# A change to a kernel

A Trainium2 kernel in Tile. Each change is traced through the code before it is run; then its result is given, and at the end why.

## The inputs

From the reference program:

~~~python
D_MODEL = 1024
BATCH = 1
SEQ = 256
DEPTH = 1
HEAD_DIM = 64
SCALE = HEAD_DIM ** -0.5
NEG_INF = -1e30
EPS = 1e-6
A_GROUPS = ((128, 1), (512, 4), (2048, 16))
A_HEADS_PER_GROUP = 4
A_HEADS = A_HEADS_PER_GROUP * len(A_GROUPS)
A_WIDTH = A_HEADS * HEAD_DIM
A_OUT = A_HEADS_PER_GROUP * HEAD_DIM
A_BLOCK = max(w // d for w, d in A_GROUPS)
LRU_WIDTH = D_MODEL // 2
LRU_BLOCKS = 8
LRU_BLOCK_DIM = LRU_WIDTH // LRU_BLOCKS
CONV_WIDTH = 4
LRU_C = 8.0
C_HEADS = 8
C_WIDTH = C_HEADS * HEAD_DIM
MOBA_BLOCK = 256
MOBA_TOPK = 3
MOBA_Q_CHUNK = 32
REL_BUCKETS = 32
REL_MAX_DIST = 2048
REL_HEADS = A_HEADS + C_HEADS
FFN_HIDDEN = -(-8 * D_MODEL // (3 * 256)) * 256
IN_SIZES = (A_WIDTH, A_WIDTH, A_WIDTH, LRU_WIDTH, LRU_WIDTH, C_WIDTH, C_WIDTH, C_WIDTH, 3 * D_MODEL)
IN_COLS = sum(IN_SIZES)
DEPTH_2 = 2
ROPE_THETA = 10000.0
Q_BLOCK = 128
A_HEADS_2 = 8
A_KV_HEADS = 2
A_WINDOW = 128
B_HEADS = 4
IDX_HEADS = 4
IDX_DIM = 64
IDX_TOPK_MAX = 256
C_HEADS_2 = 4
C_NOPE = 64
def setup_inputs(seed=0):
    out = dict(first_inputs(seed))
    for name, value in second_inputs(seed + 1).items():
        if name != "x":
            out[name + "_2"] = value
    return out
def setup_inputs(seed=0):
    import zlib
    import numpy as np
    out = dict(_drawn_inputs(seed))
    spreads = {}
    factors = {'lru_ba': 8.0,
     'lru_bx': 6.514,
     'attn_sinks_2': 5.63,
     'c_q_norm_g_2': 4.216,
     'c_kv_norm_g_2': 8.0}
    for name, (base, spread) in spreads.items():
        noise = np.random.default_rng([zlib.crc32(name.encode()), seed]).standard_normal(out[name].shape)
        drawn = base * np.exp(spread * noise) if base else spread * noise
        out[name] = jnp.asarray(drawn.astype(out[name].dtype))
    for name, factor in factors.items():
        out[name] = (out[name] * factor).astype(out[name].dtype)
    return out
~~~

## The kernel

This version passes the check below. Parts that the changes do not touch are left out, as marked.

~~~python
import math
from contextlib import ExitStack
import numpy as np
import concourse.bass as bass
import concourse.tile as tile
from concourse import mybir
F32 = mybir.dt.float32
F32R = mybir.dt.float32r
BF16 = mybir.dt.bfloat16
I32 = mybir.dt.int32
AF = mybir.ActivationFunctionType
ALU = mybir.AluOpType
AX = mybir.AxisListType
P = 128
S = 256
NT = 2
D = 1024
KT = 8
HD = 64
UNIT = 2048
# ... lines 21 to 27 left out
SLOTS = 64
C_COS, C_SIN, C_COSR, C_SINR, C_MC, C_MA, C_TRI, C_IOTA, C_G, C_T4, C_SEL, C_END = np.cumsum(
    [0, 128, 128, 64, 64, 256, 128, 128, SLOTS, 4, 16, 16]).tolist()
class Weights:
    def __init__(self, nc, dram, pool, slots):
        self.nc, self.dram = nc, dram
        self.plan, self.raws, self.ready, self.used, self.kept, self.off = [], [], [], [], [], 0
        self.free = {"raw": [], "hi": [], "lo": []}
# ... lines 36 to 41 stand in the diff
    def _slot(self, kind, phase):
        for own in (phase, None):
            for s in self.free[kind]:
                if s[2] == own:
                    return s
        return None
    def _tile(self, kind, dt, slot):
        self.free[kind].remove(slot)
        return slot[0].tile([P, UNIT], dt, tag=slot[1], name=kind, bufs=1)
    def _load(self):
        slot = self._slot("raw", self.plan[0][0])
# ... lines 53 to 56 left out
        raw = self._tile("raw", F32, slot)
# ... lines 58 to 63 left out
        phase, a, b, raw, rslot, off = self.raws[0]
# ... lines 65 to 69 left out
        hi, lo = self._tile("hi", F32R, sl[0]), self._tile("lo", F32R, sl[1])
# ... lines 71 to 87 left out
    def take(self, n=1, keep=False):
        for sl in self.used:
            self.free["hi"].append(sl[0])
            self.free["lo"].append(sl[1])
        self.used = []
        self.fill()
        u = [self.ready.pop(0) for _ in range(n)]
        if keep:
            self.kept += [r[2] for r in u]
        else:
            self.used = [r[2] for r in u]
        return [r[:2] for r in u]
    def release(self):
        self.used, self.kept = self.used + self.kept, []
class Net:
    def __init__(self, tc, ctx, ins):
        self.tc, self.nc, self.ins = tc, tc.nc, ins
        nc = self.nc
        self.V, self.A = nc.vector, nc.scalar
        self.cp, self.sp, self.xp = self.pool(ctx, "cp"), self.pool(ctx, "sp"), self.pool(ctx, "xp")
# ... lines 108 to 110 left out
        self.wt = Weights(nc, ins["W"], wp, {"raw": 3, "hi": 3, "lo": 3})
        self.ident = self.cp.tile([P, P], F32, name="ident")
        self.cst = self.cp.tile([P, C_END], F32, name="cst")
    def pool(self, ctx, name, bufs=1):
        return ctx.enter_context(self.tc.tile_pool(name=name, bufs=bufs, reuse_waits="tile"))
    def state(self, tag):
        return self.xp.tile([P, D], F32, tag=tag, name=tag, bufs=NT)
    def small(self, name, n, dt=F32, bufs=6):
        return self.sp.tile([P, n], dt, tag=f"{name}", name=name, bufs=bufs)
    def bank(self, kind):
        return self.pp.tile([P, 512], F32, tag=kind, name=f"ps_{kind}", bufs={"a": 3, "o": 1, "d": 4}[kind])
    def mm(self, o, lhsT, rhs, start, stop):
        self.nc.tensor.matmul(o, lhsT, rhs, start=start, stop=stop, skip_group_check=True)
    def mm3(self, o, xh, xl, wh, wl, start, stop):
        self.mm(o, xh, wh, start, False)
        self.mm(o, xh, wl, False, False)
        self.mm(o, xl, wh, False, stop)
    def split(self, h, l, src, scale=None):
        if scale is None:
            self.A.activation(h, src, AF.Copy)
            self.V.tensor_tensor(out=l, in0=src, in1=h.bitcast(F32), op=ALU.subtract)
        else:
            self.A.activation(h, src, AF.Copy, scale=scale)
            self.V.scalar_tensor_tensor(out=l, in0=src, scalar=scale, in1=h.bitcast(F32), op0=ALU.mult,
                                        op1=ALU.subtract)
    def rsqrt(self, v, n=1):
        V = self.V
        y, t = self.small("ry", n), self.small("rt", n)
        h = self.small("rh", n, I32)
        V.tensor_scalar(out=h, in0=v.bitcast(I32), scalar1=1, scalar2=None, op0=ALU.logical_shift_right)
        V.tensor_scalar(out=y.bitcast(I32), in0=h, scalar1=-1.0, scalar2=float(RSQRT_SEED), op0=ALU.mult, op1=ALU.add)
        for _ in range(3):
            if n == 1:
                V.scalar_tensor_tensor(out=t, in0=y, scalar=y, in1=v, op0=ALU.mult, op1=ALU.mult)
            else:
                V.tensor_tensor(out=t, in0=y, in1=y, op=ALU.mult)
                V.tensor_tensor(out=t, in0=t, in1=v, op=ALU.mult)
            V.tensor_scalar(out=t, in0=t, scalar1=-0.5, scalar2=1.5, op0=ALU.mult, op1=ALU.add)
            V.tensor_tensor(out=y, in0=y, in1=t, op=ALU.mult)
        return y
    def transposes(self, srcs):
        ps = self.bank("a")
        for i, s in enumerate(srcs):
            self.nc.tensor.transpose(ps[:s.shape[1], i * P:(i + 1) * P], s, self.ident)
        return ps
    def split_T(self, x, hl, t, ks=(0, 1), scale=None):
# ... lines 157 to 160 left out
        V = self.V
# ... lines 162 to 166 left out
        V.tensor_scalar(out=v[:, 0:1], in0=s[:, 0:1], scalar1=1.0 / D, scalar2=1e-6, op0=ALU.mult, op1=ALU.add)
        V.scalar_tensor_tensor(out=v[:, 1:2], in0=s[:, 1:2], scalar=1.0 / D, in1=v[:, 0:1], op0=ALU.mult, op1=ALU.add)
# ... lines 169 to 174 left out
def tsl(t):
    return slice(t * P, (t + 1) * P)
def flat(t):
    return t.rearrange("p a b -> p (a b)")
def body(tc, ins, out):
    with ExitStack() as ctx:
        N = Net(tc, ctx, ins)
        x = [N.state("x") for _ in range(NT)]
        for t in range(NT):
            for n in range(2):
                ns = slice(n * 512, n * 512 + 512)
                N.nc.sync.dma_start(x[t][:, ns], ins["x"][tsl(t), ns])
        N.nc.scalar.dma_start(N.ident, ins["ident"])
# ... lines 188 to 193 stand in the diff
def plan(wt):
    for w in (512,) * 6 + (256,):
        wt.want("z", (4, w), (4, w))
    wt.want("z", *[(4, 512)] * 4, (4, 512), (4, 512))
    wt.want("z", *[(4, 512)] * 6)
    wt.want("z", *[(4, 512)] * 4, (2, 1024))
# ... lines 200 to 213 left out
    tc, nc, V, A, ins, wt, mm = N.tc, N.nc, N.V, N.A, N.ins, N.wt, N.mm
# ... lines 215 to 217 left out
        tp = N.pool(ctx, "tp1", 2)
        def a4(name, dt=F32):
            return ap.tile([P, 1024], dt, tag="a4", name=name)
        def a44(name, dt=F32):
            return a4(name, dt).rearrange("p (a b) -> p a b", a=4)
        g = a4("gmix")
        nc.scalar.dma_start(g, ins["g_mix"].partition_broadcast(P))
        small = bp.tile([P, 32], F32, name="small")
# ... lines 226 to 232 left out
        xT = ([a44("xTh", F32R) for _ in range(2)], [a44("xTl", F32R) for _ in range(2)])
        for t in range(NT):
            N.rms_T(x[t], a4("sq"), g, a4("hn"), xT, t)
        xh, xl = xT
# ... lines 237 to 252 left out
        cc, cn, y, q, q2 = (bp.tile([P, 4], F32, name=f"sp{i}") for i in range(5))
        V.tensor_scalar(out=q, in0=lam, scalar1=-1.0, scalar2=None, op0=ALU.mult)
        V.tensor_tensor(out=y, in0=lam, in1=q, op=ALU.max)
        V.tensor_scalar(out=cn, in0=q, scalar1=0.0, scalar2=None, op0=ALU.max)
        A.activation(y, y, AF.Exp, scale=-1.0)
        V.tensor_scalar(out=q, in0=y, scalar1=2.0, scalar2=None, op0=ALU.add)
        V.reciprocal(q, q)
        V.tensor_tensor(out=q, in0=q, in1=y, op=ALU.mult)
        V.tensor_tensor(out=q2, in0=q, in1=q, op=ALU.mult)
        V.tensor_scalar(out=y, in0=q2, scalar1=1.0 / 19.0, scalar2=1.0 / 17.0, op0=ALU.mult, op1=ALU.add)
# ... lines 263 to 265 left out
        V.tensor_tensor(out=y, in0=y, in1=q, op=ALU.mult)
        V.scalar_tensor_tensor(out=y, in0=y, scalar=2.0, in1=cn, op0=ALU.mult, op1=ALU.add)
        V.tensor_scalar(out=cc, in0=y, scalar1=-LAM_C, scalar2=None, op0=ALU.mult)
        V.tensor_scalar(out=cn, in0=y, scalar1=LAM_C, scalar2=None, op0=ALU.mult)
# ... lines 270 to 291 left out
        pss = formB(512)
        for i in range(2):
            A.activation(xpad[:, 2 * i:2 * i + 2, 3:259], pss[i].rearrange("p (a b) -> p a b", a=2), AF.Copy)
        pss = formB(512)
# ... lines 296 to 299 left out
        dst = [(qa, i) for i in range(6)] + [(ka, i) for i in range(6)]
# ... lines 301 to 330 left out
        V.tensor_tensor(out=ig, in0=ig, in1=flat(xc), op=ALU.mult)
# ... lines 332 to 337 left out
        V.scalar_tensor_tensor(out=r_, in0=r_, scalar=1.0, in1=th, op0=ALU.add, op1=ALU.mult)
        A.activation(r_, r_, AF.Sqrt)
        V.tensor_tensor(out=ig, in0=ig, in1=r_, op=ALU.mult)
# ... lines 341 to 343 left out
        V.tensor_tensor(out=th, in0=th, in1=ge, op=ALU.mult)
# ... lines 345 to 348 left out
            PT = tp.tile([P, n, 384], F32, tag="PT", name="PT", bufs=2, padded_shape=[P, 3, 384])
            for t in range(NT):
                nk = P * (t + 1)
                lg = tp.tile([P, n, 256], F32, tag="lg", name="lg", bufs=2, padded_shape=[P, 3, 256])
# ... lines 353 to 381 left out
        mix = [N.state("m") for _ in range(NT)]
# ... lines 383 to 428 left out
        qc, kc = a4("qc"), a4("kc")
# ... lines 430 to 433 left out
        pss = formA(512)
# ... lines 435 to 438 left out
        for hp in range(4):
# ... lines 440 to 448 left out
        (wh, wl), = wt.take()
# ... lines 450 to 458 left out
def ffn_block1(N, x, mix):
    nc, V, A, ins, wt = N.nc, N.V, N.A, N.ins, N.wt
    with ExitStack() as ctx:
        ap = N.pool(ctx, "ap2", 11)
        hp = N.pool(ctx, "hp2", 2)
        ep = N.pool(ctx, "ep2")
        wt.add(ep, "f", {"raw": 1, "hi": 2, "lo": 2})
        def a4(name, dt=F32):
            return ap.tile([P, 1024], dt, tag="a4", name=name)
# ... lines 468 to 489 left out
        acc = [[N.bank("d") for _ in range(2)] for _ in range(NT)]
# ... lines 491 to 499 left out
            hf = hp.tile([P, 2, 256], F32, tag="hf", name="hf", bufs=2)
            h = [hp.tile([P, 2, 256], F32R, tag=n, name=n, bufs=3) for n in ("hh", "hl")]
# ... lines 502 to 533 left out
        for d in downs:
            down(*d)
        wt.release()
        for t in range(NT):
            for n in range(2):
                ns = slice(n * 512, n * 512 + 512)
# ... lines 540 to 546 stand in the diff
    V.memset(N.ones, 1.0)
    N.wr = cp.tile([P, KT, 32], F32, name="wr")
    nc.gpsimd.dma_start(N.wr, ins["wr"])
    N.rbias = cp.tile([P, 16], F32, name="rbias")
    nc.gpsimd.dma_start(N.rbias, ins["rbias"].partition_broadcast(P))
    N.ma = cp.tile([P, 256], F32, name="ma")
# ... lines 553 to 566 stand in the diff
            return a4(name, dt).rearrange("p (a b) -> p a b", a=4)
        def k2(name, dt=F32):
            return tp.tile([P, 512], dt, tag="k2", name=name, bufs=4)
        sink = tp.tile([P, 8], F32, name="sink", bufs=1)
        nc.gpsimd.dma_start(sink, ins["sinks"][l].partition_broadcast(P))
        nsink = tp.tile([P, 8], F32, name="nsink", bufs=1)
        V.tensor_scalar(out=nsink, in0=sink, scalar1=-1.0, scalar2=None, op0=ALU.mult)
        cg = tp.tile([P, 384], F32, name="cg", bufs=1)
        nc.gpsimd.dma_start(cg, ins["cg"][l].partition_broadcast(P))
# ... lines 576 to 582 stand in the diff
            pss = [N.bank("d") for _ in range(NT)]
            w = wt.take(2)
            for t in range(NT):
                for k in range(KT):
                    wh, wl = w[k // 4]
                    N.mm3(pss[t][:, :width], xT[0][k // 4][:, k % 4, tsl(t)], xT[1][k // 4][:, k % 4, tsl(t)],
                          wh[:, k % 4, :], wl[:, k % 4, :], k == 0, k == KT - 1)
            return pss
# ... lines 591 to 607 left out
        def four_T(r, dst, t):
            ps = N.transposes([r[:, i * P:(i + 1) * P] for i in range(4)])
            nc.any.tensor_copy(dst[:, :, tsl(t)], ps.rearrange("p (a b) -> p a b", a=4))
        def heads(r, n):
            return r.rearrange("p (h d) -> p h d", d=HD)[:, 0:n, :]
        def doubled(r):
            return r[:, 256:512].rearrange("p (k r d) -> p k r d", k=2, r=2)
        vv = tp.tile([P, NT, 448], F32, name="vv", bufs=1)
        iw = tp.tile([P, NT, 4], F32, name="iw", bufs=1)
        kc = a4("kc").rearrange("p (t c) -> p t c", t=2)
        F0, F2, F3, QC, KC = (a44(n) for n in ("F0", "F2", "F3", "QC", "KC"))
        pss = proj(484)
        for t in range(NT):
            ps = pss[t]
            A.activation(vv[:, t, 128:192], ps[:, 384:448], AF.Copy)
            A.activation(iw[:, t, :], ps[:, 448:452], AF.Copy, scale=1.0 / 16.0)
            r = k2("r")
            rope(ps[:, 0:384], t, 6, HD, C_COS, C_SIN, [(heads(r, 4), 0, 4, 1), (doubled(r), 4, 6, 2)])
# ... lines 626 to 633 stand in the diff
                r0 = (h % 2) * HD
                ps = N.bank("a")
                mm(ps[:, :nk], F0[r0:r0 + HD, h // 2, tsl(t)], F0[r0:r0 + HD, 2, :nk], True, True)
                rl = k2("rl")
                A.activation(rl[:, :nk], ps[:, :nk], AF.Relu)
                if h == 0:
                    V.tensor_scalar(out=acc[:, :nk], in0=rl[:, :nk], scalar1=iw[:, t, 0:1], scalar2=None, op0=ALU.mult)
                else:
                    V.scalar_tensor_tensor(out=acc[:, :nk], in0=rl[:, :nk], scalar=iw[:, t, h:h + 1], in1=acc[:, :nk],
                                           op0=ALU.mult, op1=ALU.add)
            V.tensor_tensor(out=acc[:, :nk], in0=acc[:, :nk], in1=mc[:, 256 - nk:], op=ALU.add)
            for _ in range(8):
                m8 = N.small("m8", 8)
                V.max(out=m8, in_=acc[:, :nk])
# ... lines 648 to 772 stand in the diff
        ns = slice(n * 512, n * 512 + 512)
        N.V.scalar_tensor_tensor(out=z[:, ns], in0=x[:, ns], scalar=ALPHA, in1=ps[n], op0=ALU.mult, op1=ALU.add,
                                 accum_out=s[:, n:n + 1])
    return s
def layer_norm(N, z, s, ln, sq, done=None):
    V, A = N.V, N.A
    m, v = N.small("zm", 1), N.small("rv", 2)
    V.tensor_scalar(out=m, in0=s[:, 0:1], scalar1=s[:, 1:2], scalar2=-1.0 / D, op0=ALU.add, op1=ALU.mult)
    A.activation(sq, z, AF.Square, bias=m, accum_out=v[:, 0:1])
    V.tensor_scalar(out=v[:, 1:2], in0=v[:, 0:1], scalar1=1.0 / D, scalar2=1e-5, op0=ALU.mult, op1=ALU.add)
    r = N.rsqrt(v[:, 1:2])
    for n in range(2):
        ns = slice(n * 512, n * 512 + 512)
        V.scalar_tensor_tensor(out=z[:, ns], in0=z[:, ns], scalar=m, in1=ln[0][:, ns], op0=ALU.add, op1=ALU.mult)
        V.scalar_tensor_tensor(out=z[:, ns], in0=z[:, ns], scalar=r, in1=ln[1][:, ns], op0=ALU.mult, op1=ALU.add)
        if done is not None:
# ... lines 789 to 899 stand in the diff
                               for g in range(4)])
            rs = slice(t * SLOTS, (t + 1) * SLOTS)
            nc.any.tensor_copy(flat(PT)[rs, :], ps[rs, :])
        base = wt.offset_next()
        y = []
        pend = []
        def down(e, h, w, ya):
            for j in range(2):
                for n in range(2):
                    ns = slice(n * 512, n * 512 + 512)
# ... lines 910 to 916 stand in the diff
                y.append(hl)
        for e in range(16):
            g = e // 4
            if e % 4 == 0:
                ya = [N.bank("d") for _ in range(2)]
            pu = N.bank("a")
            for u in range(2):
# ... lines 924 to 937 stand in the diff
            pm, pt = [], []
# ... lines 939 to 945 stand in the diff
                rs = slice(t * SLOTS, (t + 1) * SLOTS)
                V.tensor_copy(p_[rs, P:2 * P], ps[rs, :P])
                pm.append(p_[:, SLOTS:P])
                pt.append(p_[rs, P:2 * P])
            ps = N.bank("a")
            for t in range(NT):
# ... lines 952 to 960 left out
            ya = [N.bank("d") for _ in range(2)]
            for i in range(4):
                o = base + (g * 4 + i) * 3 * UNIT
                pu = N.bank("a")
                for q in range(4):
                    w = a4("ow")
# ... lines 967 to 983 stand in the diff
                V.tensor_copy(yo[:, n * 512:n * 512 + 512], ya[n])
            for t in range(NT):
                for n in range(2):
                    ns = slice(n * 512, n * 512 + 512)
                    ps = N.bank("d")
                    mm(ps, pt[t], yo[t * SLOTS:(t + 1) * SLOTS, ns], True, True)
                    V.tensor_tensor(out=z[t][:, ns], in0=z[t][:, ns], in1=ps, op=ALU.add)
        z = [N.state("x") for _ in range(NT)]
        sums = []
# ... lines 993 to 1064 left out
    qa, ka, va, xb, gb, qc, kc, vc, gates = np.split(z, np.cumsum([768, 768, 768, 512, 512, 512, 512, 512])[:8].tolist(), 1)
# ... lines 1066 to 1087 left out
        kv = ukv[l].reshape(128, 4, 128)
# ... lines 1089 to 1096 left out
    wr = np.zeros((P, KT, 32), np.float32)
# ... lines 1098 to 1115 left out
    heads = [g * 4 + j for j in range(4) for g in range(3)] + list(range(12, 20))
    kind = np.zeros((4, 20), np.float32)
# ... lines 1118 to 1129 left out
    arrays, ins = {}, {}
# ... lines 1131 to 1133 left out
        ins[name] = nc.dram_tensor(f"in_{name}_dram", a.shape, mybir.dt.from_np(a.dtype), kind="ExternalInput").ap()
# ... lines 1135 to 1139 left out
~~~

## The check

Each version is built for the chip and then run in the instruction-level simulator with its race detector on. The run must end, and the outputs must be finite and agree with the reference within bounds. A version can fail by a data race, a semaphore race, a deadlock, NaN or inf, wrong values, a read of memory that it has not written, or a refusal by the build. The simulator fills memory that was never written with NaN and refuses most reads of bytes that still belong to an earlier tile. Tile gives a tile its slot at its first write; tiles of one tag take their slots in the order in which the code first writes them, while other ready work may be reordered; a deadlock over slots is found when the kernel is built.

## Change 1, to the kernel above

~~~diff
--- before.py
+++ after.py
@@ -36,6 +36,8 @@
         self.add(pool, None, slots)
     def want(self, phase, *shapes):
         self.plan += [(phase, a, b) for a, b in shapes]
+    def own(self, kind, slot):
+        self.free[kind].append(slot)
     def add(self, pool, phase, slots):
         for kind, n in slots.items():
             self.free[kind] += [(pool, f"{kind}{i}_{phase}", phase) for i in range(n)]
@@ -188,6 +190,7 @@
         plan(N.wt)
         mix = mix_block1(N, x)
         ffn_block1(N, x, mix)
+        N.rp = N.pool(ctx, "rp")
         block2_consts(N)
         for l in range(2):
             x = block2(N, x, l, out if l == 1 else None)
@@ -540,7 +543,7 @@
                 V.tensor_tensor(out=x[t][:, ns], in0=acc[t][n], in1=x[t][:, ns], op=ALU.add)
             N.rms_T(x[t], mix[t], gl, x[t], None, t)
 def block2_consts(N):
-    nc, V, ins, cp, cst = N.nc, N.V, N.ins, N.cp, N.cst
+    nc, V, ins, cp, cst = N.nc, N.V, N.ins, N.rp, N.cst
     N.tri = cp.tile([P, P], BF16, name="tri")
     V.tensor_copy(N.tri, cst[:, C_TRI:C_TRI + P])
     N.ones = cp.tile([P, P], BF16, name="ones")
@@ -553,14 +556,15 @@
     V.tensor_copy(N.ma[:, 0:P], cst[:, C_MA:C_MA + P])
     V.tensor_copy(N.ma[:, P:256], cst[:, C_MC + P:C_MC + 256])
 def block2(N, x, l, out):
-    x1 = mixer(N, x, l)
-    return experts(N, x1, l, out)
+    x1, info = mixer(N, x, l)
+    return experts(N, x1, info, l, out)
 def mixer(N, x, l):
     nc, V, A, ins, wt, cst, mm = N.nc, N.V, N.A, N.ins, N.wt, N.cst, N.mm
     mc = cst[:, C_MC:C_MC + 256]
     with ExitStack() as ctx:
-        ap = N.pool(ctx, "ap3", 15)
+        ap = N.pool(ctx, "ap3", 11)
         tp = N.pool(ctx, "tp3", 2)
+        ep = N.pool(ctx, "ep3")
         def a4(name, dt=F32):
             return ap.tile([P, 1024], dt, tag="a4", name=name)
         def a44(name, dt=F32):
@@ -576,7 +580,8 @@
         ln = [tp.tile([P, D], F32, name=f"ln{i}", bufs=1) for i in range(2)]
         for i in range(2):
             nc.gpsimd.dma_start(ln[i], ins["ln"][l, i].partition_broadcast(P))
-        xT = tuple([a44("xT", F32R) for _ in range(2)] for _ in range(2))
+        xT = [ep.tile([P, UNIT], F32R, tag=n, name=n).rearrange("p (k a b) -> p k a b", k=2, a=4) for n in ("xh", "xl")]
+        xT = [[v[:, k] for k in range(2)] for v in xT]
         for t in range(NT):
             N.split_T(x[t], xT, t)
         def proj(width):
@@ -626,8 +631,53 @@
             kv = kc[:, t, 0:384].rearrange("p (h d) -> p h d", d=96)
             rope(ps[:, 452:484], t, 1, 32, C_COSR, C_SINR, [(kv[:, None, :, 64:96], 0, 1, 4)])
             four_T(r, F0, t)
-        bmask = []
-        for t in range(NT):
+        pss = proj(512)
+        c3 = tuple(a4(n, F32R).rearrange("p (a b) -> p a b", a=4)[:, 0:3, :] for n in ("ch", "cl"))
+        for t in range(NT):
+            ps = pss[t]
+            A.activation(vv[:, t, 0:128], ps[:, 384:512], AF.Copy)
+            cn = k2("cn")
+            s, v = N.small("ss", 2), N.small("rv", 2)
+            A.activation(cn[:, 0:256], ps[:, 0:256], AF.Square, scale=256.0 ** -0.5, accum_out=s[:, 0:1])
+            A.activation(cn[:, 256:384], ps[:, 256:384], AF.Square, accum_out=s[:, 1:2])
+            V.tensor_scalar(out=v[:, 0:1], in0=s[:, 0:1], scalar1=1e-6, scalar2=None, op0=ALU.add)
+            V.tensor_scalar(out=v[:, 1:2], in0=s[:, 1:2], scalar1=1.0 / 128.0, scalar2=1e-6, op0=ALU.mult, op1=ALU.add)
+            r = N.rsqrt(v, 2)
+            for i, (c0, c1) in enumerate(((0, 256), (256, 384))):
+                V.scalar_tensor_tensor(out=cn[:, c0:c1], in0=ps[:, c0:c1], scalar=r[:, i:i + 1], in1=cg[:, c0:c1],
+                                       op0=ALU.mult, op1=ALU.mult)
+            pt = N.transposes([cn[:, i * P:(i + 1) * P] for i in range(3)])
+            N.split(c3[0][:, :, tsl(t)], c3[1][:, :, tsl(t)], pt[:, :384].rearrange("p (a b) -> p a b", a=3))
+        wq, wk = wt.take(2)
+        for t in range(NT):
+            pq, pk = N.bank("a"), N.bank("a")
+            for k in range(2):
+                N.mm3(pq[:, :384], c3[0][:, k, tsl(t)], c3[1][:, k, tsl(t)], wq[0][:, k, :], wq[1][:, k, :], k == 0,
+                      k == 1)
+            N.mm3(pk, c3[0][:, 2, tsl(t)], c3[1][:, 2, tsl(t)], wk[0][:, 0, :], wk[1][:, 0, :], True, True)
+            qt = k2("qt")
+            qv = qt[:, 0:384].rearrange("p (h d) -> p h d", d=96)
+            A.activation(qv[:, :, 0:64], pq[:, 0:256].rearrange("p (h d) -> p h d", d=64), AF.Copy)
+            rope(pq[:, 256:384], t, 4, 32, C_COSR, C_SINR, [(qv[:, :, 64:96], 0, 4, 1)])
+            kv = kc[:, t, 0:384].rearrange("p (h d) -> p h d", d=96)
+            A.activation(kv[:, :, 0:64], pk[:, 0:256].rearrange("p (h d) -> p h d", d=64), AF.Copy)
+            V.tensor_copy(vv[:, t, 192:448], pk[:, 256:512])
+            for s, dst in ((qt, QC), (kc[:, t, :], KC)):
+                pt = N.transposes([s[:, h * 96:(h + 1) * 96] for h in range(4)])
+                nc.any.tensor_copy(dst[0:96, :, tsl(t)], pt[0:96, :].rearrange("p (a b) -> p a b", a=4))
+        pss = proj(512)
+        for t in range(NT):
+            r = k2("r")
+            rope(pss[t], t, 8, HD, C_COS, C_SIN, [(heads(r, 8), 0, 8, 1)])
+            four_T(r, F2, t)
+        pss = proj(384)
+        for t in range(NT):
+            r = k2("r")
+            rope(pss[t][:, :384], t, 6, HD, C_COS, C_SIN, [(heads(r, 4), 0, 4, 1), (doubled(r), 4, 6, 2)])
+            four_T(r, F3, t)
+        for kind, tag in (("hi", "xh"), ("lo", "xl")):
+            wt.own(kind, (ep, tag, f"a{l}"))
+        def indexer(t):
             nk = P * (t + 1)
             acc = tp.tile([P, 256], F32, tag="isc", name="isc")
             for h in range(4):
@@ -648,125 +698,159 @@
                 V.match_replace(out=acc[:, :nk], in_to_replace=m8, in_values=acc[:, :nk], imm_value=-3e38)
             V.tensor_scalar(out=acc[:, :nk], in0=acc[:, :nk], scalar1=-2e38, scalar2=NEG, op0=ALU.is_gt, op1=ALU.mult)
             V.tensor_tensor(out=acc[:, :nk], in0=acc[:, :nk], in1=mc[:, 256 - nk:], op=ALU.add)
-            bmask.append(acc[:, :nk])
-        pss = proj(512)
-        c3 = tuple(a4(n, F32R).rearrange("p (a b) -> p a b", a=4)[:, 0:3, :] for n in ("ch", "cl"))
-        for t in range(NT):
-            ps = pss[t]
-            A.activation(vv[:, t, 0:128], ps[:, 384:512], AF.Copy)
-            cn = k2("cn")
-            s, v = N.small("ss", 2), N.small("rv", 2)
-            A.activation(cn[:, 0:256], ps[:, 0:256], AF.Square, scale=256.0 ** -0.5, accum_out=s[:, 0:1])
-            A.activation(cn[:, 256:384], ps[:, 256:384], AF.Square, accum_out=s[:, 1:2])
-            V.tensor_scalar(out=v[:, 0:1], in0=s[:, 0:1], scalar1=1e-6, scalar2=None, op0=ALU.add)
-            V.tensor_scalar(out=v[:, 1:2], in0=s[:, 1:2], scalar1=1.0 / 128.0, scalar2=1e-6, op0=ALU.mult, op1=ALU.add)
-            r = N.rsqrt(v, 2)
-            for i, (c0, c1) in enumerate(((0, 256), (256, 384))):
-                V.scalar_tensor_tensor(out=cn[:, c0:c1], in0=ps[:, c0:c1], scalar=r[:, i:i + 1], in1=cg[:, c0:c1],
-                                       op0=ALU.mult, op1=ALU.mult)
-            pt = N.transposes([cn[:, i * P:(i + 1) * P] for i in range(3)])
-            N.split(c3[0][:, :, tsl(t)], c3[1][:, :, tsl(t)], pt[:, :384].rearrange("p (a b) -> p a b", a=3))
-        wq, wk = wt.take(2)
-        for t in range(NT):
-            pq, pk = N.bank("a"), N.bank("a")
-            for k in range(2):
-                N.mm3(pq[:, :384], c3[0][:, k, tsl(t)], c3[1][:, k, tsl(t)], wq[0][:, k, :], wq[1][:, k, :], k == 0,
-                      k == 1)
-            N.mm3(pk, c3[0][:, 2, tsl(t)], c3[1][:, 2, tsl(t)], wk[0][:, 0, :], wk[1][:, 0, :], True, True)
-            qt = k2("qt")
-            qv = qt[:, 0:384].rearrange("p (h d) -> p h d", d=96)
-            A.activation(qv[:, :, 0:64], pq[:, 0:256].rearrange("p (h d) -> p h d", d=64), AF.Copy)
-            rope(pq[:, 256:384], t, 4, 32, C_COSR, C_SINR, [(qv[:, :, 64:96], 0, 4, 1)])
-            kv = kc[:, t, 0:384].rearrange("p (h d) -> p h d", d=96)
-            A.activation(kv[:, :, 0:64], pk[:, 0:256].rearrange("p (h d) -> p h d", d=64), AF.Copy)
-            V.tensor_copy(vv[:, t, 192:448], pk[:, 256:512])
-            for s, dst in ((qt, QC), (kc[:, t, :], KC)):
-                pt = N.transposes([s[:, h * 96:(h + 1) * 96] for h in range(4)])
-                nc.any.tensor_copy(dst[0:96, :, tsl(t)], pt[0:96, :].rearrange("p (a b) -> p a b", a=4))
-        mix = tuple([a44("mix", F32R) for _ in range(2)] for _ in range(2))
-        def attend(blk, q, k, v, mask, scale, snk=None):
-            PT = tp.tile([P, 2, 384], F32, tag="PT", name="PT", bufs=2)
-            for t in range(NT):
-                nk = P * (t + 1)
-                lg = tp.tile([P, 2, 256], F32, tag="lg", name="lg", bufs=3)
-                m, nm, den = N.small("m", 2), N.small("nm", 2), N.small("den", 2)
+            return acc[:, :nk]
+        mix = [[a4("mix", F32R).rearrange("p (a b) -> p a b", a=8) for _ in range(2)] for _ in range(NT)]
+        def attend(t, blk, q, k, v, mask, scale, snk=None):
+            nk = P * (t + 1)
+            ps = N.bank("a")
+            lg = tp.tile([P, 2, 256], F32, tag="lg", name="lg", bufs=3)
+            m, nm, den = N.small("m", 2), N.small("nm", 2), N.small("den", 2)
+            for i in range(2):
+                mm(ps[:, i * 256:i * 256 + nk], q[i][:, tsl(t)], k[i][:, :nk], i == 0, True)
+            for i in range(2):
+                V.tensor_tensor_reduce(out=lg[:, i, :nk], in0=ps[:, i * 256:i * 256 + nk], in1=mask, scale=scale,
+                                       scalar=-3e38, op0=ALU.add, op1=ALU.max, accum_out=m[:, i:i + 1])
+            if snk is not None:
+                V.scalar_tensor_tensor(out=nm, in0=m, scalar=-1.0, in1=snk[1], op0=ALU.mult, op1=ALU.min)
+                se = N.small("se", 2)
+                V.tensor_tensor(out=se, in0=nm, in1=snk[0], op=ALU.add)
+                A.activation(se, se, AF.Exp)
+            else:
+                V.tensor_scalar(out=nm, in0=m, scalar1=-1.0, scalar2=None, op0=ALU.mult)
+            for i in range(2):
+                A.activation(lg[:, i, :nk], lg[:, i, :nk], AF.Exp, bias=nm[:, i:i + 1], accum_out=den[:, i:i + 1])
+            if snk is not None:
+                V.tensor_tensor(out=den, in0=den, in1=se, op=ALU.add)
+            V.reciprocal(den, den)
+            for i in range(2):
+                V.tensor_scalar(out=lg[:, i, :nk], in0=lg[:, i, :nk], scalar1=den[:, i:i + 1], scalar2=None, op0=ALU.mult)
+            pt = N.transposes([lg[:, i, kt * P:(kt + 1) * P] for kt in range(t + 1) for i in range(2)])
+            PT = tp.tile([P, 4, P], F32, tag="PT", name="PT", bufs=3)
+            nc.any.tensor_copy(flat(PT)[:, :2 * nk], pt[:, :2 * nk])
+            po = N.bank("o")
+            for kt in range(t + 1):
                 for i in range(2):
-                    ps = N.bank("a")
-                    mm(ps[:, :nk], q[i][:, tsl(t)], k[i][:, :nk], True, True)
-                    V.tensor_tensor_reduce(out=lg[:, i, :nk], in0=ps[:, :nk], in1=mask[t], scale=scale, scalar=-3e38,
-                                           op0=ALU.add, op1=ALU.max, accum_out=m[:, i:i + 1])
-                if snk is not None:
-                    V.scalar_tensor_tensor(out=nm, in0=m, scalar=-1.0, in1=snk[1], op0=ALU.mult, op1=ALU.min)
-                    se = N.small("se", 2)
-                    V.tensor_tensor(out=se, in0=nm, in1=snk[0], op=ALU.add)
-                    A.activation(se, se, AF.Exp)
-                else:
-                    V.tensor_scalar(out=nm, in0=m, scalar1=-1.0, scalar2=None, op0=ALU.mult)
-                for i in range(2):
-                    A.activation(lg[:, i, :nk], lg[:, i, :nk], AF.Exp, bias=nm[:, i:i + 1], accum_out=den[:, i:i + 1])
-                if snk is not None:
-                    V.tensor_tensor(out=den, in0=den, in1=se, op=ALU.add)
-                V.reciprocal(den, den)
-                for i in range(2):
-                    V.tensor_scalar(out=lg[:, i, :nk], in0=lg[:, i, :nk], scalar1=den[:, i:i + 1], scalar2=None,
-                                    op0=ALU.mult)
-                pt = N.transposes([lg[:, i, kt * P:(kt + 1) * P] for kt in range(t + 1) for i in range(2)])
-                nc.any.tensor_copy(PT.rearrange("p i (k q) -> p k i q", k=3)[:, t:2 * t + 1],
-                                   pt[:, :2 * nk].rearrange("p (k i q) -> p k i q", i=2, k=t + 1))
-            po = N.bank("o")
-            for kt in range(2):
-                for i in range(2):
-                    mm(po[i * HD:(i + 1) * HD, kt * P:256], v[i][kt], PT[:, i, kt * 256:256 + kt * P], kt == 0, kt == 1)
-            N.split(mix[0][blk // 4][:, blk % 4, :], mix[1][blk // 4][:, blk % 4, :], po[:, :256])
+                    mm(po[i * HD:(i + 1) * HD, :P], v[i][kt], PT[:, 2 * kt + i, :], kt == 0, kt == t)
+            N.split(mix[t][0][:, blk, :], mix[t][1][:, blk, :], po[:, :P])
         def values(i, off):
             return [vv[:, t, off:off + HD] for t in range(NT)]
         mcs, mas = [mc[:, 128:256], mc], [N.ma[:, 128:256], N.ma]
-        def attend_c(hp):
-            attend(6 + hp, [QC[0:96, 2 * hp + i, :] for i in range(2)], [KC[0:96, 2 * hp + i, :] for i in range(2)],
-                   [values(i, 192 + (2 * hp + i) * HD) for i in range(2)], mcs, 96.0 ** -0.5)
-        def attend_a(hp):
+        def attend_c(t, hp):
+            attend(t, 6 + hp, [QC[0:96, 2 * hp + i, :] for i in range(2)], [KC[0:96, 2 * hp + i, :] for i in range(2)],
+                   [values(i, 192 + (2 * hp + i) * HD) for i in range(2)], mcs[t], 96.0 ** -0.5)
+        def attend_a(t, hp):
             kvh = hp // 2
-            attend(hp, [F2[i * HD:(i + 1) * HD, hp, :] for i in range(2)],
-                   [F3[i * HD:(i + 1) * HD, 2 + kvh, :] for i in range(2)], [values(i, kvh * HD) for i in range(2)], mas,
-                   HD ** -0.5, (sink[:, 2 * hp:2 * hp + 2], nsink[:, 2 * hp:2 * hp + 2]))
-        def attend_b(hp):
-            attend(4 + hp, [F3[i * HD:(i + 1) * HD, hp, :] for i in range(2)],
-                   [F0[i * HD:(i + 1) * HD, 3, :] for i in range(2)], [values(i, 128) for i in range(2)], bmask,
-                   HD ** -0.5)
-        attend_c(0)
-        attend_c(1)
-        pss = proj(512)
-        for t in range(NT):
-            r = k2("r")
-            rope(pss[t], t, 8, HD, C_COS, C_SIN, [(heads(r, 8), 0, 8, 1)])
-            four_T(r, F2, t)
-        pss = proj(384)
-        for t in range(NT):
-            r = k2("r")
-            rope(pss[t][:, :384], t, 6, HD, C_COS, C_SIN, [(heads(r, 4), 0, 4, 1), (doubled(r), 4, 6, 2)])
-            four_T(r, F3, t)
-        for hp in range(4):
-            attend_a(hp)
-        for hp in range(2):
-            attend_b(hp)
+            attend(t, hp, [F2[i * HD:(i + 1) * HD, hp, :] for i in range(2)],
+                   [F3[i * HD:(i + 1) * HD, 2 + kvh, :] for i in range(2)], [values(i, kvh * HD) for i in range(2)],
+                   mas[t], HD ** -0.5, (sink[:, 2 * hp:2 * hp + 2], nsink[:, 2 * hp:2 * hp + 2]))
+        def attend_b(t, hp, mask):
+            attend(t, 4 + hp, [F3[i * HD:(i + 1) * HD, hp, :] for i in range(2)],
+                   [F0[i * HD:(i + 1) * HD, 3, :] for i in range(2)], [values(i, 128) for i in range(2)], mask, HD ** -0.5)
         blocks = ((6, 7), (0, 1), (2, 3), (4, 5))
         acc = [[N.bank("d") for _ in range(2)] for _ in range(NT)]
-        w = [None] * 4
+        w = []
         def out_part(u, t):
-            if w[u] is None:
-                w[u], = wt.take(1, u > 0)
+            if t == 0:
+                w.append(wt.take(1, True)[0])
             for i, b in enumerate(blocks[u]):
                 for n in range(2):
                     ns = slice(n * 512, n * 512 + 512)
-                    N.mm3(acc[t][n], mix[0][b // 4][:, b % 4, tsl(t)], mix[1][b // 4][:, b % 4, tsl(t)],
-                          w[u][0][:, i, ns], w[u][1][:, i, ns], u == 0 and i == 0, u == 3 and i == 1)
-        for u, t in ((0, 0), (0, 1), (1, 0), (2, 0), (3, 0), (1, 1), (2, 1), (3, 1)):
-            out_part(u, t)
+                    N.mm3(acc[t][n], mix[t][0][:, b, :], mix[t][1][:, b, :], w[u][0][:, i, ns], w[u][1][:, i, ns],
+                          u == 0 and i == 0, u == 3 and i == 1)
+        x1 = [N.state("m") for _ in range(NT)]
+        info = []
+        def finish(t):
+            residual_norm(N, x[t], acc[t], x1[t], ln, a4("sq"))
+            info.append(route(N, x1[t], a4("x1T"), t))
+        for hp in range(2):
+            attend_c(0, hp)
+        for hp in range(4):
+            attend_a(0, hp)
+        b0 = indexer(0)
+        b1 = indexer(1)
+        for hp in range(2):
+            attend_b(0, hp, b0)
+        for hp in range(2):
+            attend_c(1, hp)
+        for u in range(4):
+            out_part(u, 0)
+        finish(0)
+        for hp in range(4):
+            attend_a(1, hp)
+        for hp in range(2):
+            attend_b(1, hp, b1)
+        for u in range(4):
+            out_part(u, 1)
         wt.release()
-        x1 = [N.state("m") for _ in range(NT)]
-        for t in range(NT):
-            residual_norm(N, x[t], acc[t], x1[t], ln, a4("sq"))
-    return x1
+        finish(1)
+    return x1, info
+def route(N, x1, xT, t):
+    nc, V, A, cst, mm = N.nc, N.V, N.A, N.cst, N.mm
+    iota = cst[:, C_IOTA:C_IOTA + SLOTS]
+    gidx = cst[:, C_G:C_G + 4]
+    t4 = cst[:, C_T4:C_T4 + 16].rearrange("p (i j) -> p i j", i=4)
+    sel = cst[:, C_SEL:C_SEL + 16]
+    def w16(name):
+        return N.small("w16", 16, bufs=8)
+    def w8(name):
+        return N.small("w8", 8, bufs=10)
+    xT = xT.rearrange("p (a b) -> p a b", a=8)
+    for k in range(2):
+        ps = N.transposes([x1[:, (4 * k + i) * P:(4 * k + i + 1) * P] for i in range(4)])
+        nc.any.tensor_copy(xT[:, 4 * k:4 * k + 4, :], ps.rearrange("p (a b) -> p a b", a=4))
+    ps = N.bank("a")
+    for r in range(2):
+        for q in range(4):
+            mm(ps[q * 32:q * 32 + 32, :P], N.wr[:, 4 * r + q, :], xT[:, 4 * r + q, :], r == 0, r == 1)
+    part = N.rp.tile([P, P], F32, tag="part", name="part", bufs=2)
+    V.tensor_copy(part, ps[:, :P])
+    ps = N.bank("a")
+    mm(ps[:, :16], part, sel, True, True)
+    s, b = w16("s"), w16("b")
+    A.activation(s, ps[:, :16], AF.Exp, scale=-1.0)
+    V.tensor_scalar(out=s, in0=s, scalar1=1.0, scalar2=None, op0=ALU.add)
+    V.reciprocal(s, s)
+    V.tensor_tensor(out=b, in0=s, in1=N.rbias, op=ALU.add)
+    b4 = b.rearrange("p (g i) -> p g i", g=4)
+    pr = N.small("pr", 24)
+    pr6 = pr.rearrange("p (g i) -> p g i", g=4)
+    for o, d in ((0, 1), (3, 2), (5, 3)):
+        V.tensor_tensor(out=pr6[:, :, o:o + 4 - d], in0=b4[:, :, 0:4 - d], in1=b4[:, :, d:4], op=ALU.add)
+    gs, mg = w8("gs"), w8("mg")
+    V.tensor_reduce(out=gs[:, 0:4], in_=pr6, op=ALU.max, axis=AX.X)
+    V.tensor_reduce(out=mg[:, 0:1], in_=gs[:, 0:4], op=ALU.max, axis=AX.X)
+    V.scalar_tensor_tensor(out=gs[:, 4:8], in0=gs[:, 0:4], scalar=mg[:, 0:1], in1=gidx, op0=ALU.is_equal, op1=ALU.mult)
+    V.tensor_reduce(out=mg[:, 1:2], in_=gs[:, 4:8], op=ALU.min, axis=AX.X)
+    gb = N.small("gb", 4, BF16)
+    V.tensor_scalar(out=gb, in0=gidx, scalar1=mg[:, 1:2], scalar2=None, op0=ALU.is_equal)
+    gsel = w8("gsel")
+    V.tensor_scalar(out=gsel[:, 0:4], in0=gidx, scalar1=mg[:, 1:2], scalar2=None, op0=ALU.is_equal)
+    pc = N.bank("a")
+    mm(pc[:, 0:4], N.tri, gb, True, True)
+    mm(pc[:, 4:8], N.ones, gb, False, True)
+    slot = w8("slot")
+    V.scalar_tensor_tensor(out=slot[:, 0:4], in0=pc[:, 0:4], scalar=1.0, in1=gsel[:, 0:4], op0=ALU.add, op1=ALU.mult)
+    pm = N.rp.tile([P, 5, SLOTS], F32R, tag="pm", name="pm", bufs=2)
+    nc.gpsimd.memset(pm[:, 0, :].bitcast(F32), 0.0)
+    V.tensor_tensor(out=pm[:, 1:5, :], in0=iota[:, None, :].to_broadcast([P, 4, SLOTS]),
+                    in1=slot[:, 0:4, None].to_broadcast([P, 4, SLOTS]), op=ALU.is_equal)
+    V.tensor_copy(slot[:, 4:8], pc[:, 4:8])
+    gt, eq = (N.small(z, 64, bufs=2).rearrange("p (g i j) -> p g i j", g=4, i=4) for z in ("gt", "eq"))
+    bj = b4[:, :, None, :].to_broadcast([P, 4, 4, 4])
+    bi = b4[:, :, :, None].to_broadcast([P, 4, 4, 4])
+    V.tensor_tensor(out=gt, in0=bj, in1=bi, op=ALU.is_gt)
+    V.tensor_tensor(out=eq, in0=bj, in1=bi, op=ALU.is_equal)
+    V.tensor_tensor(out=eq, in0=eq, in1=t4[:, None, :, :].to_broadcast([P, 4, 4, 4]), op=ALU.mult)
+    V.tensor_tensor(out=gt, in0=gt, in1=eq, op=ALU.add)
+    rk, gw = w16("rk"), w16("gw")
+    rk4 = rk.rearrange("p (g i) -> p g i", g=4)
+    V.tensor_reduce(out=rk4, in_=gt, op=ALU.add, axis=AX.X)
+    V.scalar_tensor_tensor(out=rk4, in0=rk4, scalar=2.0, in1=gsel[:, 0:4, None].to_broadcast([P, 4, 4]),
+                           op0=ALU.is_lt, op1=ALU.mult)
+    V.tensor_tensor_reduce(out=gw, in0=rk, in1=s, scale=1.0, scalar=0.0, op0=ALU.mult, op1=ALU.add, accum_out=mg[:, 2:3])
+    V.reciprocal(mg[:, 2:3], mg[:, 2:3])
+    V.tensor_scalar(out=gw, in0=gw, scalar1=mg[:, 2:3], scalar2=None, op0=ALU.mult)
+    return pm, gw, slot
 def residual(N, x, ps, z):
     s = N.small("zs", 2)
     for n in range(2):
@@ -789,111 +873,51 @@
             done(n)
 def residual_norm(N, x, ps, z, ln, sq):
     layer_norm(N, z, residual(N, x, ps, z), ln, sq)
-def experts(N, x1, l, out):
+def experts(N, x1, info, l, out):
     tc, nc, V, A, ins, wt, cst, mm = N.tc, N.nc, N.V, N.A, N.ins, N.wt, N.cst, N.mm
     iota = cst[:, C_IOTA:C_IOTA + SLOTS]
-    gidx = cst[:, C_G:C_G + 4]
-    t4 = cst[:, C_T4:C_T4 + 16].rearrange("p (i j) -> p i j", i=4)
-    sel = cst[:, C_SEL:C_SEL + 16]
     with ExitStack() as ctx:
-        ap = N.pool(ctx, "ap4", 16)
+        ap = N.pool(ctx, "ap4", 4)
         tp = N.pool(ctx, "tp4", 2)
-        wt.add(tp, f"m{l}", {"raw": 1})
+        wt.add(tp, f"m{l}", {"raw": 1, "hi": 1, "lo": 1})
         def a4(name, dt=F32):
             return ap.tile([P, 1024], dt, tag="a4", name=name)
-        def k2(name, dt=F32):
-            return tp.tile([P, 512], dt, tag="k2", name=name, bufs=4)
-        def w16(name):
-            return N.small("w16", 16, bufs=8)
-        def w8(name):
-            return N.small("w8", 8, bufs=10)
+        def k1(name, dt=F32):
+            return tp.tile([P, 256], dt, tag="k1", name=name, bufs=4)
         ln = [tp.tile([P, D], F32, name=f"lo{i}", bufs=1) for i in range(2)]
         for i in range(2):
             nc.gpsimd.dma_start(ln[i], ins["ln"][l, 2 + i].partition_broadcast(P))
-        xg = [a4("xg", F32R).rearrange("p (h g t s) -> p h g t s", h=2, g=4, t=2) for _ in range(KT)]
+        xg = tp.tile([P, 4, KT, 2, P], F32R, name="xg", bufs=1)
         gws = N.small("gws", 16)
-        pw, pc = N.bank("o"), N.bank("a")
-        PM, gates, slots = [], [], []
-        for t in range(NT):
-            xT = a4("x1T").rearrange("p (a b) -> p a b", a=8)
-            for k in range(2):
-                ps = N.transposes([x1[t][:, (4 * k + i) * P:(4 * k + i + 1) * P] for i in range(4)])
-                nc.any.tensor_copy(xT[:, 4 * k:4 * k + 4, :], ps.rearrange("p (a b) -> p a b", a=4))
-            hl = a4("x1h", F32R), a4("x1l", F32R)
+        hls = [tp.tile([P, UNIT], F32R, tag=f"x{n}", name=f"x{n}", bufs=1) for n in "hl"]
+        for t in range(NT):
+            pm, gw, slot = info[t]
+            hl = [h[:, t * D:(t + 1) * D] for h in hls]
             for n in range(2):
                 ns = slice(n * 512, n * 512 + 512)
                 N.split(hl[0][:, ns], hl[1][:, ns], x1[t][:, ns])
-            ps = N.bank("a")
-            for r in range(2):
-                for q in range(4):
-                    mm(ps[q * 32:q * 32 + 32, :P], N.wr[:, 4 * r + q, :], xT[:, 4 * r + q, :], r == 0, r == 1)
-            part = k2("part")
-            V.tensor_copy(part[:, :P], ps[:, :P])
-            ps = N.bank("a")
-            mm(ps[:, :16], part[:, :P], sel, True, True)
-            s, b = w16("s"), w16("b")
-            A.activation(s, ps[:, :16], AF.Exp, scale=-1.0)
-            V.tensor_scalar(out=s, in0=s, scalar1=1.0, scalar2=None, op0=ALU.add)
-            V.reciprocal(s, s)
-            V.tensor_tensor(out=b, in0=s, in1=N.rbias, op=ALU.add)
-            b4 = b.rearrange("p (g i) -> p g i", g=4)
-            pr = N.small("pr", 24)
-            pr6 = pr.rearrange("p (g i) -> p g i", g=4)
-            for o, d in ((0, 1), (3, 2), (5, 3)):
-                V.tensor_tensor(out=pr6[:, :, o:o + 4 - d], in0=b4[:, :, 0:4 - d], in1=b4[:, :, d:4], op=ALU.add)
-            gs, mg = w8("gs"), w8("mg")
-            V.tensor_reduce(out=gs[:, 0:4], in_=pr6, op=ALU.max, axis=AX.X)
-            V.tensor_reduce(out=mg[:, 0:1], in_=gs[:, 0:4], op=ALU.max, axis=AX.X)
-            V.scalar_tensor_tensor(out=gs[:, 4:8], in0=gs[:, 0:4], scalar=mg[:, 0:1], in1=gidx, op0=ALU.is_equal,
-                                   op1=ALU.mult)
-            V.tensor_reduce(out=mg[:, 1:2], in_=gs[:, 4:8], op=ALU.min, axis=AX.X)
-            gb = N.small("gb", 4, BF16)
-            V.tensor_scalar(out=gb, in0=gidx, scalar1=mg[:, 1:2], scalar2=None, op0=ALU.is_equal)
-            gsel = w8("gsel")
-            V.tensor_scalar(out=gsel[:, 0:4], in0=gidx, scalar1=mg[:, 1:2], scalar2=None, op0=ALU.is_equal)
-            mm(pc[:, t * 8:t * 8 + 4], N.tri, gb, t == 0, True)
-            mm(pc[:, t * 8 + 4:t * 8 + 8], N.ones, gb, False, True)
-            slot = w8("slot")
-            V.scalar_tensor_tensor(out=slot[:, 0:4], in0=pc[:, t * 8:t * 8 + 4], scalar=1.0, in1=gsel[:, 0:4],
-                                   op0=ALU.add, op1=ALU.mult)
-            pm = tp.tile([P, 5, SLOTS], F32R, tag="pm", name="pm")
-            nc.gpsimd.memset(pm[:, 0, :].bitcast(F32), 0.0)
-            V.tensor_tensor(out=pm[:, 1:5, :], in0=iota[:, None, :].to_broadcast([P, 4, SLOTS]),
-                            in1=slot[:, 0:4, None].to_broadcast([P, 4, SLOTS]), op=ALU.is_equal)
             for k in range(KT):
                 ps = N.bank("d")
                 for i in range(2):
                     mm(ps[:, i * 256:i * 256 + 256], hl[i][:, k * P:(k + 1) * P], flat(pm[:, 1:5, :]), i == 0, True)
-                src = ps.rearrange("p (h g s) -> p h g s", h=2, g=4)
+                src = ps.rearrange("p (h g s) -> p g h s", h=2, g=4)
+                dst = xg[:, :, k, :, t * SLOTS:(t + 1) * SLOTS]
                 if k % 2:
-                    V.tensor_copy(xg[k][:, :, :, t, :], src)
+                    V.tensor_copy(dst, src)
                 else:
-                    A.activation(xg[k][:, :, :, t, :], src, AF.Copy)
-            gt, eq = (N.small(z, 64).rearrange("p (g i j) -> p g i j", g=4, i=4) for z in ("gt", "eq"))
-            bj = b4[:, :, None, :].to_broadcast([P, 4, 4, 4])
-            bi = b4[:, :, :, None].to_broadcast([P, 4, 4, 4])
-            V.tensor_tensor(out=gt, in0=bj, in1=bi, op=ALU.is_gt)
-            V.tensor_tensor(out=eq, in0=bj, in1=bi, op=ALU.is_equal)
-            V.tensor_tensor(out=eq, in0=eq, in1=t4[:, None, :, :].to_broadcast([P, 4, 4, 4]), op=ALU.mult)
-            V.tensor_tensor(out=gt, in0=gt, in1=eq, op=ALU.add)
-            rk, gw = w16("rk"), w16("gw")
-            rk4 = rk.rearrange("p (g i) -> p g i", g=4)
-            V.tensor_reduce(out=rk4, in_=gt, op=ALU.add, axis=AX.X)
-            V.scalar_tensor_tensor(out=rk4, in0=rk4, scalar=2.0, in1=gsel[:, 0:4, None].to_broadcast([P, 4, 4]),
-                                   op0=ALU.is_lt, op1=ALU.mult)
-            V.tensor_tensor_reduce(out=gw, in0=rk, in1=s, scale=1.0, scalar=0.0, op0=ALU.mult, op1=ALU.add,
-                                   accum_out=mg[:, 2:3])
-            V.reciprocal(mg[:, 2:3], mg[:, 2:3])
-            V.tensor_scalar(out=gw, in0=gw, scalar1=mg[:, 2:3], scalar2=None, op0=ALU.mult)
+                    A.activation(dst, src, AF.Copy)
+            pw = N.bank("a")
+            rs = slice(t * SLOTS, (t + 1) * SLOTS)
             for g in range(4):
-                mm(pw[t * SLOTS:(t + 1) * SLOTS, 4 * g:4 * g + 4], pm[:, 1 + g, :].bitcast(F32), gw[:, 4 * g:4 * g + 4],
-                   g == 0, True)
-            PM.append(pm)
-            gates.append(gw)
-            slots.append(slot)
-        V.tensor_copy(gws, pw[:, 0:16])
+                mm(pw[rs, 4 * g:4 * g + 4], pm[:, 1 + g, :].bitcast(F32), gw[:, 4 * g:4 * g + 4], g == 0, True)
+            V.tensor_copy(gws[rs, :], pw[rs, 0:16])
+        for kind, tag in (("hi", "xh"), ("lo", "xl")):
+            wt.own(kind, (tp, tag, f"m{l}"))
+        PM, gates, slots = zip(*info)
+        cm = N.small("cm", 4)
         cmax = N.small("cmax", 1, I32)
-        V.tensor_reduce(out=cmax, in_=pc[:, 0:16].rearrange("p (t c) -> p t c", t=2)[:, :, 4:8], op=ALU.max, axis=AX.XY)
+        V.tensor_tensor(out=cm, in0=slots[0][:, 4:8], in1=slots[1][:, 4:8], op=ALU.max)
+        V.tensor_reduce(out=cmax, in_=cm, op=ALU.max, axis=AX.X)
         PT = tp.tile([P, 4, P], F32R, name="PTm", bufs=1)
         for t in range(NT):
             ps = N.transposes([flat(PM[t][:, 1 - t + g:2 + g, :]).bitcast(F32) if t else PM[t][:, 1 + g, :].bitcast(F32)
@@ -910,7 +934,7 @@
                     N.mm3(ya[n], h[0][:, tsl(j)], h[1][:, tsl(j)], w[0][:, j, ns], w[1][:, j, ns], e % 4 == 0 and j == 0,
                           e % 4 == 3 and j == 1)
             if e % 4 == 3:
-                hl = a4("yh", F32R), a4("yl", F32R)
+                hl = [xg[:, e // 4, 4 * i:4 * i + 4].rearrange("p k h s -> p (k h s)") for i in range(2)]
                 for n in range(2):
                     ns = slice(n * 512, n * 512 + 512)
                     N.split(hl[0][:, ns], hl[1][:, ns], ya[n])
@@ -924,14 +948,13 @@
                 (wh, wl), = wt.take()
                 for k in range(4):
                     kk = u * 4 + k
-                    N.mm3(pu, xg[kk][:, 0, g].rearrange("p t s -> p (t s)"), xg[kk][:, 1, g].rearrange("p t s -> p (t s)"),
-                          wh[:, k, :], wl[:, k, :], kk == 0, kk == 7)
-            hf = k2("hf")
-            A.activation(hf[:, 0:256], pu[:, 0:256], AF.Silu)
-            V.scalar_tensor_tensor(out=hf[:, 0:256], in0=hf[:, 0:256], scalar=gws[:, e:e + 1], in1=pu[:, 256:512],
+                    N.mm3(pu, xg[:, g, kk, 0, :], xg[:, g, kk, 1, :], wh[:, k, :], wl[:, k, :], kk == 0, kk == 7)
+            hf = k1("hf")
+            A.activation(hf, pu[:, 0:256], AF.Silu)
+            V.scalar_tensor_tensor(out=hf, in0=hf, scalar=gws[:, e:e + 1], in1=pu[:, 256:512],
                                    op0=ALU.mult, op1=ALU.mult)
             ps = N.transposes([hf[:, tsl(j)] for j in range(2)])
-            h = k2("hh", F32R)[:, 0:256], k2("hl", F32R)[:, 0:256]
+            h = k1("hh", F32R), k1("hl", F32R)
             N.split(h[0], h[1], ps[:, 0:256])
             down(e, h, wt.take()[0], ya)
         def overflow(g, z):
@@ -939,7 +962,7 @@
             for t in range(NT):
                 s2 = N.small("s2", 1)
                 V.tensor_scalar(out=s2, in0=slots[t][:, g:g + 1], scalar1=-float(SLOTS), scalar2=None, op0=ALU.add)
-                p_ = k2("opm")
+                p_ = k1("opm")
                 V.memset(p_[:, 0:SLOTS], 0.0)
                 V.tensor_scalar(out=p_[:, SLOTS:P], in0=iota, scalar1=s2, scalar2=None, op0=ALU.is_equal)
                 ps = N.transposes([p_[:, (1 - t) * SLOTS:P]])
@@ -967,17 +990,18 @@
                     nc.sync.dma_start(w, ins["W"][:, o + q * 1024:o + q * 1024 + 1024])
                     for k in range(2):
                         mm(pu, xo[:, 2 * q + k, :], w[:, k * 512:k * 512 + 512], q == 0 and k == 0, q == 3 and k == 1)
-                hf = k2("ohf")
-                A.activation(hf[:, 0:256], pu[:, 0:256], AF.Silu)
-                V.scalar_tensor_tensor(out=hf[:, 0:256], in0=hf[:, 0:256], scalar=gw[:, g * 4 + i:g * 4 + i + 1],
+                hf = k1("ohf")
+                A.activation(hf, pu[:, 0:256], AF.Silu)
+                V.scalar_tensor_tensor(out=hf, in0=hf, scalar=gw[:, g * 4 + i:g * 4 + i + 1],
                                        in1=pu[:, 256:512], op0=ALU.mult, op1=ALU.mult)
                 ps = N.transposes([hf[:, tsl(j)] for j in range(2)])
-                V.tensor_copy(hf[:, 256:512], ps[:, 0:256])
+                hT = k1("ohT")
+                V.tensor_copy(hT, ps[:, 0:256])
                 for j in range(2):
                     w = a4("ow")
                     nc.sync.dma_start(w, ins["W"][:, o + 2 * UNIT + j * 1024:o + 2 * UNIT + j * 1024 + 1024])
                     for n in range(2):
-                        mm(ya[n], hf[:, 256 + j * P:256 + (j + 1) * P], w[:, n * 512:n * 512 + 512], i == 0 and j == 0,
+                        mm(ya[n], hT[:, tsl(j)], w[:, n * 512:n * 512 + 512], i == 0 and j == 0,
                            i == 3 and j == 1)
             yo = a4("oy")
             for n in range(2):
~~~

### Trace

1. The diff, in order.
- `Weights.own` appends one slot to a free list.
- `body` opens pool `rp`; `block2_consts` places `tri`, `ones`, `wr`, `rbias`, `ma` there.
- `block2` passes `info` from `mixer` to `experts`.
- `mixer`: `ap3` 15 to 11 slots; new pool `ep3`; `xT` becomes two `[P, 2048]` tiles, tags `xh`, `xl`.
- The projections move ahead; `xh`/`xl` go to the weight lists, phase `a{l}`; the indexer becomes a function.
- `attend` runs per `t`: both heads' scores in one bank `a`, `PT` `[P, 4, 128]` with 3 slots, `mix[t]` `[P, 8, 128]`.
- `out_part` keeps four units; `finish(t)` calls the new `route` (`part`, `pm` in `rp`; `pc` per call).
- `experts`: `ap4` 16 to 4; extra `hi`/`lo` slots; `k2` becomes `k1`; `xg` is one 32 KiB tile; `pw` in bank `a` per `t`; `cmax` comes from `slot[:, 4:8]`.
- `down` writes `y` into `xg`; the overflow path gets `ohT`.

2. `ap3` with 11 slots: can the build deadlock? Through the projections `kc, F0, ch, cl, QC, KC, F2, F3` make 8. `kc`, `ch`, `cl` are last read in the `wq, wk` loop. `rope` is left out.

3. Weight slots. `wt.take(1, True)` runs for u = 0..3 at t = 0 and holds four `hi`/`lo` pairs until `wt.release()`. Three come from `{"hi": 3, "lo": 3}` and the fourth from `wt.own(kind, (ep, tag, f"a{l}"))`. `_tile` allocates `[P, UNIT]` under the same tag with `bufs=1`, so its first write waits for `xT`'s last reader, in `proj(384)`, which precedes `own`. The `plan` lines naming the phase are left out. In `experts`, `hls` is last read by the gather matmuls, before its `own`.

4. PSUM slots. `acc[0]` (2 of tag `d`) is first written in `out_part(0, 0)`, after the last `pss` reader; `acc[1]` takes the other two. `route` uses bank `a` tiles one after another; `pc` ends at `V.tensor_copy(slot[:, 4:8], pc[:, 4:8])`. No tag is over-subscribed.

5. Written-bits in the scores: `mm(ps[:, i * 256:i * 256 + nk], q[i][:, tsl(t)], k[i][:, :nk], i == 0, True)`. At t = 0, i = 0 writes columns 0:128 with start, clearing the bank on four quadrants. i = 1 writes 256:384 on clear bits and overwrites. At t = 1 the ranges are 0:256 and 256:512. The reduce reads exactly those columns, so the values are right if the writes do not collide.

6. Row tiles of that same pair: may both write one bank?
- `attend_c`: `QC[0:96, 2 * hp + i, :]` and `KC[0:96, ...]` start at partition 0 for both i. One row position, in queue order.
- `attend_a(0, 0)`: `F2[i * HD:(i + 1) * HD, hp, :]` and `F3[i * HD:(i + 1) * HD, 2 + kvh, :]`. i = 0 contracts partitions 0:64 and i = 1 partitions 64:128, two different row tiles. Each output covers partitions 0:128 of the same bank.
- The two matmuls are neighbours on TensorE. Neither reads what the other writes, their columns are disjoint, and no line puts a wait between them.
- The Trainium skill, "PSUM — Partial Sum Buffer", states that different row tiles cannot access one bank at once, that software must synchronize them, and that such a pair on one bank × quadrant raises the collision error. A different address in the bank still collides. Program order of matmuls does not help: "TensorE: Matmul & The Clock Gate" shows row tiles running concurrently, starting a few nanoseconds apart.
- Tile gives two TensorE instructions queue order only. The removed block had `ps = N.bank("a")` inside `for i in range(2)`, so each row tile had its own live tile; that separation went with it.
- The pair recurs in `attend_a` for hp = 0..3 and `attend_b` (`F3`, `F0` halves) for hp = 0, 1, at both t, in both layers. Finding: a PSUM bank conflict, first at `attend_a(0, 0)` of layer 0.

7. Value matmuls: `mm(po[i * HD:(i + 1) * HD, :P], v[i][kt], PT[:, 2 * kt + i, :], kt == 0, kt == t)`. The contraction spans all 128 partitions. i selects output partitions 0:64 or 64:128, different quadrants, each started at kt = 0. The transposes come in order kt, then i, giving index `2 * kt + i`. At t = 0 the copy fills 256 columns and indices 0, 1 are read; at t = 1 it fills 512 and 0..3 are read.

8. `mix[t][*][:, blk, :]`. For t = 0, blocks 6, 7, 0..3, 4, 5 are written before `out_part(u, 0)`. For t = 1, blocks 6, 7 come early and 0..5 precede `out_part(u, 1)`. `b0` and `b1` occupy the two `isc` slots of `tp3`. Every block has a writer.

9. `route` results. `slot[:, 0:4]` and `slot[:, 4:8]` are both written before `cm` reads them. `pm` has 2 slots for t = 0, 1. One layer allocates 8 `w8` tiles against 10 slots, and 8 `w16` against 8. GpSimd's memset targets SBUF. The `slot` instruction has one PSUM input.

10. `experts` main path. `xg[:, :, k, :, t * 64:(t + 1) * 64]` over k = 0..7 and t = 0, 1 covers the tile, and the source order `p g h s` matches. `pw[rs, ...]` and `gws[rs, :]` use 0:64, then 64:128, in separate banks. `y` for group g overwrites `xg[:, g, 0:4]` and `xg[:, g, 4:8]`, 1024 elements each, at e = 3, 7, 11, 15, after the group's last `pu` matmul. The next expert reads group g + 1. `hf`, `hh`, `hl` take 3 of 4 `k1` slots.

11. Overflow path. Two `opm` stay live until `mm(ps, pt[t], ...)`; `ohf` and `ohT` fill the other two slots. `ohf` is freed by its transposes and `ohT` by its matmuls, both before the next trip's writes. Lines 952 to 960 and the end of `experts` are left out.

12. SBUF in `experts`, bytes per partition. Weights 73728, state 16384, `ap4` 16384, raw 8192, hi/lo 16384, `xh`/`xl` 16384, `xg` 32768, `lo` 8192, `k1` 4096, `PTm` 2048: 194560. `cp` adds 4496 and `rp` 6208, giving 205264. The printed `small` tags add about 5900 with 32-byte padding, giving about 211200 of roughly 212992. The printed tiles fit; left-out tiles cannot be added. `mixer` trades 16 KiB of `ap3` for `ep3` and grows little.

13. Weighing. No printed line gives a build refusal or a slot cycle, though the margin of step 12 is thin and the phase name of step 3 is unseen. The conflict of step 6 follows from the operands alone and stands on every schedule. It comes before any value can go wrong. The forecast is a data race, reported as a PSUM bank conflict between two row tiles at the score matmuls of `attend_a(0, 0)`.

Verdict before the run: it fails with a data race (chance of passing: 13 in 100).

### Result

The version failed with a data race.

~~~text
PsumBankConflict: PSUM bank conflict (core 0): PE WRITE(ps_a_5026) and the earlier PE WRITE(ps_a_5026) both use PSUM bank 2, partitions 0-31, and nothing orders them: the earlier instruction is PE instruction #3081 and engine PE is only synchronized with PE instructions through #3073. PSUM collision: two Tensor Engine matmuls from different row tiles (stationary operands at SBUF partitions 0 and 64, tiling mode 64x128) write the same PSUM bank quadrant (partitions 0-127 and 0-127) without ordering. The PE array runs different row tiles of one tiling mode concurrently; on trn2 this is NRT error 1004 (PSUM_COLLISION) at 4 or more fp32 columns per matmul and silently wrong sums at 1-2 columns.
Prior Instruction I-5031 :  PE Matmult out=[dt.float32@ps_a_5026_set:[[512, 128], [1, 128]]] in=[dt.float32@F3_4463_set+512:[[1024, 64], [1, 128]], dt.float32@F2_4462_set:[[1024, 64], [1, 128]]] start_tensor_calc=True stop_tensor_calc=True tile_size=(64, 128) tile_position=(0, 0) 
Current Instruction I-5032 :  PE Matmult out=[dt.float32@ps_a_5026_set+256:[[512, 128], [1, 128]]] in=[dt.float32@F3_4463_set+66048:[[1024, 64], [1, 128]], dt.float32@F2_4462_set+65536:[[1024, 64], [1, 128]]] start_tensor_calc=False stop_tensor_calc=True tile_size=(64, 128) tile_position=(64, 0)  update:S[PE_49]+=2
~~~

## Trying a fix

Step 6 found it. I-5031 (PE #3081) and I-5032 are `attend_a(0, 0)`, i = 0 and 1: row positions 0 and 64, both into `ps_a_5026`, bank 2, with waits only through #3073.

~~~diff
--- before.py
+++ after.py
@@ -703,11 +703,10 @@
         def attend(t, blk, q, k, v, mask, scale, snk=None):
             nk = P * (t + 1)
-            ps = N.bank("a")
             lg = tp.tile([P, 2, 256], F32, tag="lg", name="lg", bufs=3)
             m, nm, den = N.small("m", 2), N.small("nm", 2), N.small("den", 2)
             for i in range(2):
-                mm(ps[:, i * 256:i * 256 + nk], q[i][:, tsl(t)], k[i][:, :nk], i == 0, True)
-            for i in range(2):
-                V.tensor_tensor_reduce(out=lg[:, i, :nk], in0=ps[:, i * 256:i * 256 + nk], in1=mask, scale=scale,
+                ps = N.bank("a")
+                mm(ps[:, :nk], q[i][:, tsl(t)], k[i][:, :nk], True, True)
+                V.tensor_tensor_reduce(out=lg[:, i, :nk], in0=ps[:, :nk], in1=mask, scale=scale,
                                        scalar=-3e38, op0=ALU.add, op1=ALU.max, accum_out=m[:, i:i + 1])
             if snk is not None:
~~~

Each head's scores now open and fill their own bank, so the two row tiles no longer meet; a bank is reused only after its reduce has read it. Two score tiles and the transposes fit the three `a` slots, and SBUF is unchanged. The `route` matmuls and the printed `experts` ones of the main path contract all 128 partitions, and the overflow ones take a bank each. The risk left is a second fault in code that the first run never reached, such as the lent weight slots. Chance of passing: 83 in 100.

The patched version passed the check.

The run confirms the separate banks and the fit of two score tiles and the transposes in three `a` slots; the patched version was not run on a chip. It cures the fault in `attend_a` and `attend_b`. It gives up the packing of two heads' scores into one bank, in `attend_c` too, where both heads start at partition 0 and shared a row position. The forecast's "the overflow ones take a bank each" is true of the `mm(ps, pt[t], ...)` matmuls, whose operands start at partition 0 or 64. It is not true of `pu` and `ya[n]`, each of which collects eight matmuls, but those contract all 128 partitions. Lines 952 to 960 of the overflow path are left out, so its other matmuls cannot be read.

## Why change 1 failed

The deciding rule is in the Trainium skill, "PSUM — Partial Sum Buffer": different row tiles must not write one bank × quadrant at once, even at different columns. Before the change, `ps` was taken inside `for i in range(2)`, so each row tile had its own live tile. A chip would be harmed too: the skill page gives error 1004 at 4 or more fp32 columns per matmul, and these write 128 or 256.

The trace in hindsight. Step 6 decided it and holds. Step 9 is loose in one detail, since `cm` reads only `slot[:, 4:8]` and not `slot[:, 0:4]`. Steps 2, 3 and 11 rested on left-out lines (`rope`, the phase names in `plan`, part of `overflow`), and step 12 left unprinted tiles out of its total. The patched version keeps all of those lines and passed, which settles the slot, phase and space doubts for this build. The `attend_b` recurrence was not reported in the failing run; the change in `attend` removes it too. The trace named no second fault, and none showed.

To carry over. When a change packs several matmul outputs into one PSUM tile, read the start partition of each matmul's operands. Tile puts no such wait between two TensorE writes, so under Tile separate PSUM tiles are the plain remedy.
